# A change to a kernel

A Trainium2 kernel in raw Bass. Each change is traced through the code before it is run; then its result is given, and at the end why.

## The inputs

From the reference program:

~~~python
D_MODEL = 2048
BATCH = 1
SEQ = 256
DEPTH = 1
DEC_BATCH = 1
DEC_SEQ = 512
PAST_LEN = 128
MLA_HEADS = 8
Q_LORA = 512
KV_LORA = 256
QK_NOPE = 128
QK_ROPE = 64
QK_HEAD = QK_NOPE + QK_ROPE
V_HEAD = 128
MLA_WIDTH = MLA_HEADS * V_HEAD
ROPE_THETA = 10000.0
Q_BLOCK = 128
GDN_HEADS = 8
GDN_DK = 128
GDN_DV = 128
GDN_WIDTH = GDN_HEADS * GDN_DV
QKV_GDN = 2 * GDN_HEADS * GDN_DK + GDN_HEADS * GDN_DV
CONV_W = 5
CHUNK = 64
MIX_WIDTH = MLA_WIDTH + GDN_WIDTH
SPLITS = (Q_LORA, KV_LORA, QK_ROPE, QKV_GDN, GDN_WIDTH, GDN_HEADS, GDN_HEADS, GDN_HEADS, GDN_HEADS)
IN_COLS = Q_LORA + KV_LORA + QK_ROPE + QKV_GDN + GDN_WIDTH + 4 * GDN_HEADS
N_EXPERTS = 16
EXPERT_FF = 1024
CAPACITY_FACTOR = 2
EPS = 1e-6
kernel_name = "hybrid_mla_gdn_ec_encoder"
_drawn_inputs = setup_inputs
def setup_inputs(seed: int = 0) -> dict:
    key = jax.random.key(seed)
    ks = jax.random.split(key, 24)
    f32 = jnp.float32
    def nrm(k, shape, scale):
        return jax.random.normal(k, shape, f32) * scale
    def gain(k, n):
        return 1.0 + 0.02 * jax.random.normal(k, (DEPTH, n), f32)
    dt = jnp.exp(jax.random.uniform(ks[12], (2, DEPTH, GDN_HEADS), f32, math.log(1e-3), math.log(1e-1)))
    dt_bias = dt + jnp.log(-jnp.expm1(-dt))
    a_log = jnp.log(jax.random.uniform(ks[13], (2, DEPTH, GDN_HEADS), f32, 1.0, 16.0))
    return {
        "x_prompt": jax.random.normal(ks[0], (BATCH, SEQ, D_MODEL), f32),
        "x_sample": jax.random.normal(ks[1], (DEC_BATCH, DEC_SEQ, D_MODEL), f32),
        "norm1_g": gain(ks[2], D_MODEL),
        "w_in": nrm(ks[3], (DEPTH, D_MODEL, IN_COLS), D_MODEL ** -0.5),
        "q_a_norm_g": gain(ks[4], Q_LORA),
        "w_q_b": nrm(ks[5], (DEPTH, Q_LORA, MLA_HEADS * QK_HEAD), Q_LORA ** -0.5),
        "kv_a_norm_g": gain(ks[6], KV_LORA),
        "w_kv_b": nrm(ks[7], (DEPTH, KV_LORA, MLA_HEADS * (QK_NOPE + V_HEAD)), KV_LORA ** -0.5),
        "q_norm_g": gain(ks[8], QK_HEAD),
        "k_norm_g": gain(ks[9], QK_HEAD),
        "conv_w": nrm(ks[10], (DEPTH, CONV_W, QKV_GDN), CONV_W ** -0.5),
        "a_log_fwd": a_log[0],
        "a_log_bwd": a_log[1],
        "dt_bias_fwd": dt_bias[0],
        "dt_bias_bwd": dt_bias[1],
        "gdn_norm_g": gain(ks[11], GDN_DV),
        "w_o": nrm(ks[14], (DEPTH, MIX_WIDTH, D_MODEL), MIX_WIDTH ** -0.5),
        "norm2_g": gain(ks[15], D_MODEL),
        "w_router": nrm(ks[16], (DEPTH, D_MODEL, N_EXPERTS), D_MODEL ** -0.5),
        "w_gate": nrm(ks[17], (DEPTH, N_EXPERTS, D_MODEL, EXPERT_FF), D_MODEL ** -0.5),
        "w_up": nrm(ks[18], (DEPTH, N_EXPERTS, D_MODEL, EXPERT_FF), D_MODEL ** -0.5),
        "w_down": nrm(ks[19], (DEPTH, N_EXPERTS, EXPERT_FF, D_MODEL), EXPERT_FF ** -0.5),
    }
def setup_inputs(seed=0):
    import zlib
    import numpy as np
    out = dict(_drawn_inputs(seed))
    spreads = {}
    factors = {'norm1_g': 3.309,
     'q_a_norm_g': 8.0,
     'kv_a_norm_g': 8.0,
     'q_norm_g': 8.0,
     'k_norm_g': 8.0,
     'gdn_norm_g': 4.25,
     'norm2_g': 3.691}
    for name, (base, spread) in spreads.items():
        noise = np.random.default_rng([zlib.crc32(name.encode()), seed]).standard_normal(out[name].shape)
        drawn = base * np.exp(spread * noise) if base else spread * noise
        out[name] = __import__('jax').numpy.asarray(drawn.astype(out[name].dtype))
    for name, factor in factors.items():
        out[name] = (out[name] * factor).astype(out[name].dtype)
    return out
~~~

## The kernel

This version passes the check below. Parts that the changes do not touch are left out, as marked.

~~~python
import math
from contextlib import ExitStack
import numpy as np
import concourse.bass as bass
from concourse import mybir
F32 = mybir.dt.float32
U32 = mybir.dt.uint32
ALU = mybir.AluOpType
ACT = mybir.ActivationFunctionType
AX = mybir.AxisListType.X
P = 128
D = 2048
SP_, SS_ = 256, 512
T = SP_ + SS_
NT = T // P
TILES_P = SP_ // P
KD = D // P
QL, KVL, ROPE, NOPE, VH = 512, 256, 64, 128, 128
QH = NOPE + ROPE
HALF = ROPE // 2
# ... lines 21 to 26 left out
NE, FF = 16, 1024
CP, CS = 2 * SP_ // NE, 2 * SS_ // NE
CT = CP + CS
# ... lines 30 to 39 left out
N_PART = 6
# ... lines 41 to 83 left out
class Kernel:
    def __init__(self, nc, a, ctx):
        self.nc, self.a, self.ctx = nc, a, ctx
        self.psum = ctx.enter_context(nc.psum_tensor("psum", [P, 8, 512], F32))
        sb = self.sb
# ... lines 89 to 99 left out
    def sb(self, name, shape, dt=F32, ctx=None):
        return (ctx or self.ctx).enter_context(self.nc.sbuf_tensor(name, shape, dt))
    def sem(self, name, ctx=None):
        return (ctx or self.ctx).enter_context(self.nc.semaphore(name))
# ... lines 104 to 114 left out
    def __init__(self, eng, sem, base=0):
        self.eng, self.sem, self.base, self.n = eng, sem, base, 0
# ... lines 117 to 122 left out
def latents(k):
    nc, a, ps = k.nc, k.a, k.psum
# ... lines 125 to 127 left out
    k.ring = [flat[u // 3][:, 4096 * (u % 3):4096 * (u % 3) + 4096] for u in range(6)]
# ... lines 129 to 131 left out
    k.part = nc.dram_tensor("output_part", [N_PART, P, 512], F32).ap()
    k.wt = nc.dram_tensor("weight_sums", [4, 2, P, H * 512], F32).ap()
    k.slot = [k.wbuf[:, v // 2, H * (v % 2):H * (v % 2) + H, :] for v in range(4)]
    k.s_ring = [k.sem(f"unit_loaded{q}") for q in range(6)]
    k.ring_base = [16 * COMBOS] * 2 + [8 * COMBOS] * 2 + [0] * 2
# ... lines 137 to 140 left out
    sb = lambda n, s: k.sb(n, s, ctx=L)
# ... lines 142 to 145 left out
    k.rows = nc.dram_tensor("gate_rows", [2, NT, H, 2, P], F32).ap()
# ... lines 147 to 165 left out
    with ExitStack() as c:
        sb = lambda n, s: k.sb(n, s, ctx=c)
        sem = lambda n: k.sem(n, c)
# ... lines 169 to 197 left out
        s_first = sem("transpose_constants_loaded")
# ... lines 199 to 203 left out
        s_acc = sem("projection_done")
# ... lines 205 to 212 left out
        s_ga = sem("gate_scalar")
# ... lines 214 to 219 left out
        with block_ctx as block:
            @block.sync
            def _(sp):
# ... lines 223 to 226 left out
                def load_w(g):
                    if g >= 2:
                        sp.wait_ge(s_acc, NT * (g - 1))
# ... lines 230 to 238 left out
                def comb_load(u):
                    q, j, half = u // 4, (u // 2) % 2, u % 2
# ... lines 241 to 246 left out
                def comb_store(lo, hi):
                    for u in range(lo, hi):
                        q, j, half = u // 4, (u // 2) % 2, u % 2
# ... lines 250 to 255 left out
                sp.dma_start(k.square[:], a["square"][:, 0:5 * P]).then_inc(s_first, 16)
                sp.dma_start(n1g[:], a["norm1_g"].rearrange("o (p k) -> p (o k)", k=KD)).then_inc(s_first, 16)
# ... lines 258 to 292 left out
                sp.wait_ge(s_acc, 2 * NT + Z_AT[7, 2] + 1)
# ... lines 294 to 304 left out
            def _(act):
# ... lines 306 to 322 left out
                def latent(u, n):
                    acc = ps[:, u % 3, :]
                    act.wait_ge(s_acc, u + 1)
# ... lines 326 to 338 left out
                    nc.scalar.copy(abr[:, :, :, t], acc[:, NKV:NKV + 32].rearrange("p (k x) -> p k x", k=2)).then_inc(s_lat, 1)
# ... lines 340 to 349 left out
                nc.scalar.activation(gt[:, 1, :], gt[:, 1, :], ACT.Exp, scale=-1.0).then_inc(s_ga, 1)
                nc.scalar.activation(gt[:, 3, :], abr[:, 1].rearrange("p x t -> p (x t)"), ACT.Exp, scale=-1.0).then_inc(s_ga, 1)
                act.wait_ge(s_const, NCONST)
                nc.scalar.activation(alog[:], alog[:], ACT.Exp).then_inc(s_ga, 1)
                act.wait_ge(s_ga, 1)
                nc.scalar.activation(gt[:, 1, :], gt[:, 1, :], ACT.Ln, bias=1.0).then_inc(s_ga, 1)
# ... lines 356 to 363 left out
            def _(dve):
                st = Steps(dve, s_vec)
                st.done(nc.vector.memset(eps_sb[:], EPS))
                dve.wait_ge(s_first, 32)
# ... lines 368 to 387 left out
                def product(p, i):
                    n = Z_AT[p, i]
                    dve.wait_ge(s_acc, 2 * NT + n + 1)
# ... lines 391 to 422 left out
                dve.wait_ge(s_ga, 4)
# ... lines 424 to 491 left out
            def _(pool):
                st = Steps(pool, s_comb)
                for u in range(COMBOS):
                    w = comb[:, u % 2]
                    pool.wait_ge(s_cl[u % 2], 32 * (u // 2 + 1))
                    odd = w.rearrange("p (g h) c -> p g h c", h=2)[:, :, 1]
                    st.done(nc.gpsimd.tensor_tensor(w[:, 0:2], odd, w[:, 0:2], ALU.subtract))
                    st.settle()
                    st.done(nc.gpsimd.tensor_tensor(w[:, 3], w[:, 3], w[:, 0], ALU.subtract))
                    st.settle()
                    st.done(nc.gpsimd.tensor_tensor(w[:, 2], w[:, 2], w[:, 3], ALU.subtract))
            @block.tensor
            def _(pe):
                pe.wait_ge(s_first, 32)
# ... lines 506 to 514 left out
                def project(u, lo=0, hi=KD):
# ... lines 516 to 529 left out
                    if hi == KD:
                        last.then_inc(s_acc, 1)
# ... lines 532 to 553 left out
                def z_product(p, i):
                    n = Z_AT[p, i]
                    tokens = {1: a11, 2: a12, 3: zsum, 4: a22, 5: zsum, 6: zsum, 7: zsum}[p][i]
# ... lines 557 to 574 left out
                    for d in range(HK):
                        last = nc.tensor.matmul(ps[:, n % 3, :], tokens[:, d, :], weights[:, d, :], start=(d == 0), stop=(d == HK - 1))
                    last.then_inc(s_acc, 1)
# ... lines 578 to 594 left out
                    for i in range(3):
                        z_product(p, i)
                pe.wait_ge(s_gv, 7)
                pe.wait_ge(k.s_wa, 32)
# ... lines 599 to 604 stand in the diff
        last = nc.tensor.matmul(ps[:, 5, 0:2 * QH], k.qlT[:, kk, t * P:(t + 1) * P], k.wq[:, kk, :],
                                start=(kk == 0), stop=(kk == 3))
    last.then_inc(s_pq, 1)
    if wait_kv:
        wait_kv()
    for kk in range(2):
        last = nc.tensor.matmul(ps[:, 6, :], k.kvlT[:, kk, t * P:(t + 1) * P], k.wkv[:, kk, :],
                                start=(kk == 0), stop=(kk == 1))
    last.then_inc(s_pkv, 1)
def attention(k):
    nc, a, ps = k.nc, k.a, k.psum
    units = [(h, s, t) for h in range(2) for s in range(2) for t in range(*SEGS[s])]
    NU = len(units)
    N = HP * NU
    BATCHES = ([("q", h, b) for h in range(2) for b in range(2)] + [("k", h, b) for h in range(2) for b in range(2)]
               + [("kr", 0, b) for b in range(2)] + [("qr", 0, b) for b in range(2)])
    NB = len(BATCHES)
    BY_ACT, BY_DVE = (0, 1, 2, 3, 8, 9), (4, 5, 6, 7, 10, 11)
    last_unit = lambda g: max(u for u in range(NU) if 2 * units[u][0] + units[u][1] == g)
    GROUP_END = {last_unit(g): g for g in range(4)}
    with ExitStack() as c:
        sb = lambda n, s: k.sb(n, s, ctx=c)
        sem = lambda n: k.sem(n, c)
        wq, wkv = k.wq, k.wkv
        spare = k.wbuf[:, 1].rearrange("p k n -> p (k n)")
        pT = spare[:, 0:8 * SS_].rearrange("p (b j q) -> p b j q", b=2, j=4)
        qT = spare[:, 8 * SS_:8 * SS_ + 4 * T].rearrange("p (b h t) -> p b h t", b=2, h=2)
        kg = sb("kg", [P, NT, ROPE])
        gain = sb("gain", [P, 2, QH])
        slot = k.wg[:, 1].rearrange("p k n -> p (k n)")
# ... lines 635 to 666 left out
        s_ta = sem("mla_stored_scalar")
# ... lines 668 to 688 left out
        with nc.Block() as block:
            @block.sync
            def _(sp):
                sp.dma_start(gain[:, 0, :], a["q_norm_g"][0].partition_broadcast(P)).then_inc(s_c, 16)
                sp.dma_start(gain[:, 1, :], a["k_norm_g"][0].partition_broadcast(P)).then_inc(s_c, 16)
                sp.dma_start(gcol[:, 0:1], a["q_norm_g"][0, 0:NOPE].rearrange("(p o) -> p o", o=1)).then_inc(s_c, 16)
                sp.dma_start(gcol[:, 1:2], a["k_norm_g"][0, 0:NOPE].rearrange("(p o) -> p o", o=1)).then_inc(s_c, 16)
                def load_w(i):
                    sp.wait_ge(s_pq, i * NT)
                    sp.dma_start(wq[:], wq_d[:, :, i * 2 * QH:(i + 1) * 2 * QH]).then_inc(s_w, 16)
                    sp.wait_ge(s_pkv, i * NT)
                    sp.dma_start(wkv[:], wkv_d[:, :, i * 2 * (NOPE + VH):(i + 1) * 2 * (NOPE + VH)]).then_inc(s_w, 16)
                load_w(1)
                for m in range(3):
                    sp.wait_ge(s_zg, 3 + m + 1)
                    sp.dma_start(k.zs[Z_PAIRS[m][1], :, 0:512], pr[:, m, :]).then_inc(s_out, 16)
                for i in range(HP):
                    if i + 2 < HP:
                        load_w(i + 2)
                    sp.wait_ge(s_mix, 4 * (i + 1))
                    sp.dma_start(k.mix[2 * i:2 * i + 2].rearrange("h p t -> p h t"), mix_sb[:]).then_inc(s_out, 16)
                sp.wait_ge(s_out, HP * 16 + 48)
            @block.tensor
            def _(pe):
                def project(i, t):
                    n = i * NT + t
                    if t == 0:
                        pe.wait_ge(s_w, 32 * (i + 1))
                        if i:
                            pe.wait_ge(s_ta, 6 * i)
# ... lines 719 to 722 left out
                def transposes(i, b):
                    kind, h, half = BATCHES[b]
# ... lines 725 to 730 left out
                    elif i == 0 and b >= 4:
                        pe.wait_ge(s_ta, b - 3)
                    elif i and b < 6:
                        pe.wait_ge(s_ta, 6 * i + b - 1)
                    elif i and b < 10:
                        pe.wait_ge(s_tv, 6 * i + b - 5)
                    elif i:
                        pe.wait_ge(s_ta, 6 * i + b - 5)
# ... lines 739 to 749 left out
                def scores(n):
# ... lines 751 to 753 left out
                    if n % NU == 0:
                        pe.wait_ge(s_ta, 6 * (i + 1))
# ... lines 756 to 787 left out
                def first_qkv(lo, hi):
                    for step in range(lo, min(hi, 2 * KD)):
                        d = step % KD
                        if step == 0:
                            pe.wait_ge(k.s_wg[0], 16)
                            pe.wait_ge(s_ta, 6 * HP)
# ... lines 794 to 838 left out
            def _(dve):
# ... lines 840 to 860 left out
                def store(i, b):
                    kind, h, half = BATCHES[b]
                    dve.wait_ge(s_tp, i * NB + b + 1)
                    cols = slice(3 * half * P, 3 * half * P + 3 * P)
                    if kind == "qr":
                        nc.vector.tensor_copy(qrT[:, i % 2, cols], ps[:, turn_bank(i, b), 0:3 * P]).then_inc(s_tv, 1)
                    else:
                        nc.vector.tensor_scalar(kT[:, i % 2, h, cols], ps[:, turn_bank(i, b), 0:3 * P], gcol[:, 1:2], None, ALU.mult).then_inc(s_tv, 1)
# ... lines 869 to 942 left out
            def _(pool):
                pool.wait_ge(s_c, 64)
                st = Steps(pool, s_pool)
                for i in range(HP):
                    pool.wait_ge(s_sq, i * NT + NT)
                    qr = qraw[:, :, :, NOPE:]
                    st.done(nc.gpsimd.tensor_tensor(qr, qr, bcast(bcast(gain[:, 0, NOPE:], 1, 2), 1, NT), ALU.mult))
                    st.settle()
                    lo, hi = qr[..., 0:HALF], qr[..., HALF:]
                    st.done(nc.gpsimd.tensor_tensor(tmp[:, 0], lo, cos2, ALU.mult))
                    st.done(nc.gpsimd.tensor_tensor(tmp[:, 1], hi, sin2, ALU.mult))
                    st.settle()
                    if i:
                        pool.wait_ge(s_tp, NB * i)
                    st.done(nc.gpsimd.tensor_tensor(qrot[..., 0:HALF], tmp[:, 0], tmp[:, 1], ALU.subtract))
                    st.settle()
                    st.done(nc.gpsimd.tensor_tensor(tmp[:, 0], hi, cos2, ALU.mult))
                    st.done(nc.gpsimd.tensor_tensor(tmp[:, 1], lo, sin2, ALU.mult))
                    st.settle()
                    nc.gpsimd.tensor_tensor(qrot[..., HALF:], tmp[:, 0], tmp[:, 1], ALU.add).then_inc(s_qr, 1)
                    pool.wait_ge(s_qr, i + 1)
            @block.scalar
            def _(act):
# ... lines 966 to 998 left out
                def store(i, b):
                    kind, h, half = BATCHES[b]
                    act.wait_ge(s_tp, i * NB + b + 1)
                    cols = slice(3 * half * P, 3 * half * P + 3 * P)
                    if kind == "q":
                        nc.scalar.activation(qT[:, i % 2, h, cols], ps[:, turn_bank(i, b), 0:3 * P], ACT.Copy, scale=gcol[:, 0:1]).then_inc(s_ta, 1)
                    else:
                        if i:
                            act.wait_ge(s_sc, NU * i)
                        nc.scalar.copy(krT[0:ROPE, 0, cols], ps[0:ROPE, turn_bank(i, b), 0:3 * P])
                        nc.scalar.copy(krT[ROPE:P, 1, cols], ps[ROPE:P, turn_bank(i, b), 0:3 * P]).then_inc(s_ta, 1)
# ... lines 1010 to 1017 left out
                def store_probs(n):
# ... lines 1019 to 1024 left out
                    nc.scalar.copy(pT[:, g % 2, 0:w, q0:q0 + P], ps[:, 2 + n % 2, 0:w * P].rearrange("p (j q) -> p j q", q=P)).then_inc(s_ptc, 1)
# ... lines 1026 to 1073 left out
def deltanet(k):
    nc, a, ps = k.nc, k.a, k.psum
# ... lines 1076 to 1080 left out
    with ExitStack() as c:
        sb = lambda n, s: k.sb(n, s, ctx=c)
        sem = lambda n: k.sem(n, c)
# ... lines 1084 to 1167 left out
        part = [(pre, y)[o // 3][:].rearrange("p b n -> p (b n)")[:, 512 * (o % 3):512 * (o % 3) + 512] for o in range(N_PART)]
# ... lines 1169 to 1179 left out
        with nc.Block() as block:
            @block.sync
            def _(sp):
# ... lines 1183 to 1236 left out
            def _(pe):
# ... lines 1238 to 1288 left out
                def gram(i, r):
# ... lines 1290 to 1298 left out
                    for x in range(2):
                        tiles = group_tiles(2 * r + x)
                        for d in range(2):
                            cols = slice(tiles[d] * P, tiles[d] * P + P)
# ... lines 1303 to 1361 left out
                def output(i):
                    pe.wait_ge(s_on, i + 1)
                    pe.wait_ge(s_oc, (i + 1) * NG)
                    for b in range(4):
                        h, half = b // 2, b % 2
# ... lines 1367 to 1395 left out
                def round_(i, r):
                    c, more = 2 + r, i + 1 < HP
                    a, b = IN_LEVEL[r]
                    for lv in range(1, LV + 1):
                        at = (a + b) * (lv - 1)
# ... lines 1401 to 1456 left out
            def _(act):
                st = Steps(act, s_act)
                act.wait_ge(s_vec, 3)
                def copy_tile(i, c):
# ... lines 1461 to 1467 left out
                    nc.scalar.copy(pre[:, c % 2, 2 + SP_ + 4:2 + SP_ + 4 + SS_], ps[:, b, 0:SS_]).then_inc(s_copied, 1)
                    act.wait_ge(s_proj, n + 1)
                    nc.scalar.copy(pre[:, c % 2, 2:2 + SP_], ps[:, b + 1, 0:SP_]).then_inc(s_pre, 1)
                def silu(i, c):
# ... lines 1472 to 1482 left out
                    nc.scalar.activation(dst[:, SP_:T], y[:, c % 2, SP_ + 4:SP_ + 4 + SS_], ACT.Silu).then_inc(s_silu, 1)
# ... lines 1484 to 1499 left out
                def store_kv(i, b):
# ... lines 1501 to 1503 left out
                    nc.scalar.copy(dst[:, t:t + 2].rearrange("p t h c -> p (t h c)"), ps[:, bank, :]).then_inc(s_kvc, 1)
# ... lines 1505 to 1511 left out
                def vectors(i, g):
# ... lines 1513 to 1524 left out
                    row = rows[:, x, :, 0]
                    nc.scalar.activation(row, row, ACT.Exp).then_inc(s_eg, 1)
                def store_inverse(i, r, x):
                    act.wait_ge(s_tr[x], i * 3 + r + 1)
                    nc.scalar.copy(tinv[:, x].rearrange("p n c -> p (n c)"), ps[:, x, :]).then_inc(s_t[x], 1)
                def scan(i, g, part):
                    x, tiles = g % 2, group_tiles(g)
                    z = 4 + 2 * x
                    if part == 1:
                        act.wait_ge(s_vn, i * NG + g + 1)
                        nc.scalar.copy(vn[:].rearrange("p n c -> p (n c)"), ps[:, z + 1, :]).then_inc(s_vc, 1)
# ... lines 1536 to 1545 left out
                def store_output(i):
                    for b in range(4):
                        h, half = b // 2, b % 2
                        act.wait_ge(s_ot, i * 4 + b + 1)
                        dst = mix_sb[:, h] if i + 1 < HP else k.mixT[:, 2 * H - 2 + h]
                        nc.scalar.copy(dst[:, 3 * half * P:3 * (half + 1) * P], ps[:, 4 + b, 0:3 * P]).then_inc(s_om, 1)
# ... lines 1552 to 1627 left out
            def _(dve):
# ... lines 1629 to 1728 left out
                def copy_part(o):
# ... lines 1730 to 1732 left out
                    nc.vector.tensor_copy(part[o], ps[:, 2 + o % 2, :]).then_inc(s_pa, 1)
# ... lines 1734 to 1778 left out
            def _(pool):
# ... lines 1780 to 1828 left out
                for i in range(HP):
# ... lines 1830 to 1833 left out
                    for r in range(3):
# ... lines 1835 to 1839 left out
                        if r == 1 and i + 1 == HP:
                            pool.wait_ge(k.s_mix, 32)
                            for even, odd in PAIRS:
                                o = k.mixT[:, 0:H, odd * P:(odd + 1) * P]
                                nc.gpsimd.tensor_tensor(o, k.mixT[:, 0:H, even * P:(even + 1) * P], o, ALU.subtract).then_inc(s_convv, 1)
# ... lines 1845 to 1847 left out
def output_and_route(k):
    nc, a, ps = k.nc, k.a, k.psum
    R = k.route_ctx = k.ctx.enter_context(ExitStack())
    k.idx = k.sb("idx", [NE, CT], U32, R)
    k.idx_row = k.sb("idx_row", [1, NE * CT], U32, R)
    k.vals = k.sb("top_vals", [NE, CT], F32, R)
    k.idxf = k.sb("top_idx", [NE, CT], F32, R)
    k.s_ix = k.sem("indices_ready", R)
    k.x2 = k.sb("x2", [P, NT, D], F32, R)
# ... lines 1857 to 1863 stand in the diff
    UNIT = [u // 2 for u in range(24)] + [10, 11] + list(range(12, 22))
    PRODUCTS += [(p, j, 2) for p in (2, 6, 5, 3, 7, 4) for j in range(2)]
    NU = len(PRODUCTS)
    NV = UNIT[-1] + 1
    last_use = [max(u for u in range(NU) if UNIT[u] == v) for v in range(NV)]
# ... lines 1869 to 1880 left out
    with ExitStack() as c:
        sb = lambda n, s, dt=F32: k.sb(n, s, dt, c)
        sem = lambda n: k.sem(n, c)
        mixT, wo = k.mixT, k.wo
        x2 = k.x2
        xn = sb("xn", [P, 2, D])
        xnT = [k.mixT[:, :, t * P:(t + 1) * P] for t in ORDER]
        part = xn[:].rearrange("p b d -> p (b d)")[:, 0:N_PART * 512].rearrange("p (o c) -> p o c", c=512)
        sums = k.slot[3].rearrange("p q n -> p (q n)").rearrange("p (b x q c) -> p b x q c", b=2, x=2, q=H)
# ... lines 1890 to 1903 left out
        affT = sb("affT", [NE, T])
        left = sb("left", [NE, 2, SS_])
        vals, idxf = k.vals, k.idxf
        idx = k.idx
        idx_d = nc.dram_tensor("selected", [NE, CT], U32).ap()
# ... lines 1909 to 1911 left out
        s_acc = sem("output_projected")
        s_x2 = sem("residual_added")
# ... lines 1914 to 1919 left out
        s_td = sem("xnT_stored_vector")
        s_ta = sem("xnT_stored_scalar")
        s_lg = sem("logits")
        s_lm = sem("logit_max")
        s_le = sem("logit_exp")
        s_af = sem("affinity")
        s_at = sem("affinity_transposed")
        s_atc = sem("affinity_stored")
        s_xg = sem("last_tile_gained")
# ... lines 1929 to 1934 stand in the diff
            @block.sync
            def _(sp):
                def load_w(v):
                    u = UNIT.index(v)
                    p, j, _ = PRODUCTS[u]
                    if v >= 3:
                        sp.wait_ge(s_acc, last_use[v - 3] + 1)
# ... lines 1942 to 1945 left out
                    sp.dma_start(k.slot[v % 3], src).then_inc(s_w[v % 3], 16)
                def first_unit(u):
                    for x, src in enumerate(gate_unit(a, 0, u)):
                        sp.dma_start(k.ring[u][:, 2 * FF * x:2 * FF * x + 2 * FF], src).then_inc(k.s_ring[u], 16)
                def rows_out(o):
                    t = ORDER[o]
                    sp.wait_ge(s_x2, done_at[o] + 1)
                    sp.dma_start(k.y_rows(t), x2[:, t, :]).then_inc(s_out, 16)
                def indices_out(n, part):
                    sp.wait_ge(s_sel, n)
                    sp.dma_start(idx_d[:, part], idx[:, part]).then_inc(k.s_ga, 16)
                    sp.wait_ge(k.s_ga, 32 * n - 16)
                    sp.dma_start(k.idx_row.rearrange("o (e t) -> o e t", e=NE)[:, :, part],
                                 idx_d[:, part].unsqueeze(0)).then_inc(k.s_ga, 16)
# ... lines 1960 to 1965 left out
                sp.dma_start(part, k.part.rearrange("o p n -> p o n")).then_inc(k.s_mix, 16)
# ... lines 1967 to 1985 left out
                for v in range(NV - 3, NV):
                    sp.wait_ge(s_acc, last_use[v] + 1)
# ... lines 1988 to 1993 left out
            def _(pe):
                def accumulate(u):
# ... lines 1996 to 1999 left out
                    if u >= 3:
                        pe.wait_ge(s_x2, u - 2)
                    for q in range(NEAR if u < 2 else 0, H):
# ... lines 2003 to 2006 left out
                        if q == H - 1:
                            last.then_inc(s_acc, 1)
# ... lines 2009 to 2014 left out
                def transposes(o, b):
                    if b == 0:
                        pe.wait_ge(s_xn, o + 1)
                    if o:
                        pe.wait_ge((s_td, s_ta)[b % 2], 2 * o - 1 + b // 2)
# ... lines 2020 to 2023 left out
                def router(o, b):
                    if o == 0 and b == 0:
                        pe.wait_ge(s_r, 48)
                    elif b == 0:
                        pe.wait_ge(s_le, o)
                        if affinities[o]:
                            pe.wait_ge(s_atc, affinities[o])
                    pe.wait_ge((s_td, s_ta)[b % 2], 2 * o + 1 + b // 2)
# ... lines 2032 to 2036 left out
                def affinity(o):
                    pe.wait_ge(s_af, o + 1)
                    if o < NT - 1:
                        pe.wait_ge(s_le, routers[o])
# ... lines 2041 to 2043 left out
                def last_transposes(p):
                    j = SLICES[p]
                    pe.wait_ge(s_xg, p + 1)
                    pe.wait_ge((s_td, s_ta)[j % 2], 2 * (NT - 1) - 1 + j // 2)
# ... lines 2048 to 2051 left out
                def last_router(p):
                    if p == 0:
                        pe.wait_ge(s_x2, NU - 1)
                    if p < 3:
                        pe.wait_ge(s_ta, 2 * (NT - 1) + p + 1)
                    else:
                        pe.wait_ge(s_td, 2 * (NT - 1) + 1)
# ... lines 2059 to 2064 left out
                for u in range(NU):
# ... lines 2066 to 2073 left out
                affinity(NT - 1)
                pe.wait_ge(s_xn, NT)
                for b in range(4):
                    for j in range(4):
# ... lines 2078 to 2083 stand in the diff
                st.done(nc.vector.memset(eps_sb[:], EPS))
                def add(u):
                    p, j, i = PRODUCTS[u]
                    even, odd = PAIRS[i]
# ... lines 2088 to 2091 left out
                    if u:
                        dve.wait_ge(s_x2, u)
                    st.settle()
                    dve.wait_ge(s_acc, u + 1)
                    bank = ps[:, u % 3, :]
                    both = x2[:, odd, :].rearrange("p (h s c) -> p s h c", h=2, s=2)[:, j]
                    left, right = slice(512 * j, 512 * j + 512), slice(1024 + 512 * j, 1536 + 512 * j)
# ... lines 2099 to 2108 left out
                    last.then_inc(s_x2, 1)
                def add_part(u):
# ... lines 2111 to 2113 left out
                    dve.wait_ge(s_x2, u + 1)
# ... lines 2115 to 2141 left out
                def store(o):
                    for b in (0, 2):
                        dve.wait_ge(s_tp, 4 * o + b + 1)
                        nc.vector.tensor_copy(xnT[o][:, 4 * b:4 * b + 4, :], ps[:, 3 + b, :].rearrange("p (k c) -> p k c", k=4)).then_inc(s_td, 1)
                def softmax(o):
# ... lines 2147 to 2156 left out
                    dve.wait_ge(s_le, o + 1)
# ... lines 2158 to 2164 left out
                def top(c0, S, v0, lo, hi):
                    for r in range(lo, hi):
# ... lines 2167 to 2170 left out
                        st.done(nc.vector.max_index(idx[:, v0 + 8 * r:v0 + 8 * r + 8], v, src))
                        st.done(nc.vector.match_replace(o, v, src, -1.0))
                        st.settle()
                def gain(u):
# ... lines 2175 to 2177 left out
                    dve.wait_ge(s_x2, u + 1)
# ... lines 2179 to 2182 left out
                for u in range(NU):
# ... lines 2184 to 2186 left out
                    if u >= NU - 4:
# ... lines 2188 to 2193 left out
                        sum4(0)
                        sum4(1)
                    if u == 16:
                        sum2(2)
# ... lines 2198 to 2203 stand in the diff
                        norm(done_at.index(u))
                    if u in AFFINITY:
                        store_affinity(AFFINITY[u])
                    if u == 29:
                        dve.wait_ge(s_atc, NT - 2)
                        top(SP_, SS_, 0, 0, 3)
                    if u == 30:
                        top(SP_, SS_, 0, 3, 6)
                    if u == 31:
                        top(SP_, SS_, 0, 6, CS // 8)
                        nc.vector.tensor_copy(idxf[:, 0:CS], idx[:, 0:CS]).then_inc(s_sel, 1)
# ... lines 2215 to 2218 left out
                j = SLICES[3]
                nc.vector.tensor_copy(xgT[:, 4 * j:4 * j + 4, :].rearrange("p k c -> p (k c)"), ps[:, 3 + j, :]).then_inc(s_td, 1)
                softmax(NT - 1)
                store_affinity(NT - 1)
# ... lines 2223 to 2228 stand in the diff
                st = Steps(act, s_act, k.act_steps)
                act.wait_ge(s_vec, 1)
                def square(u):
                    t, j = FINAL[u]
                    act.wait_ge(s_x2, u + 1)
# ... lines 2234 to 2243 left out
                def store(o):
                    for b in (1, 3):
                        act.wait_ge(s_tp, 4 * o + b + 1)
                        nc.scalar.copy(xnT[o][:, 4 * b:4 * b + 4, :], ps[:, 3 + b, :].rearrange("p (k c) -> p k c", k=4)).then_inc(s_ta, 1)
                def exponent(o):
# ... lines 2249 to 2251 left out
                    nc.scalar.activation(aff[:, t, :], logits(o), ACT.Exp, bias=lmax[:, t:t + 1],
                                         accum_out=lsum[:, t:t + 1], **scale).then_inc(s_le, 1)
                def store_last(p):
                    j = SLICES[p]
                    act.wait_ge(s_tp, 4 * (NT - 1) + p + 1)
                    nc.scalar.copy(xgT[:, 4 * j:4 * j + 4, :].rearrange("p k c -> p (k c)"), ps[:, 3 + j, :]).then_inc(s_ta, 1)
# ... lines 2258 to 2264 left out
                for u in range(NU):
                    if u in TURN:
                        store(TURN[u])
                    if u == NU - 1:
                        for p in range(3):
# ... lines 2270 to 2275 stand in the diff
                        rms(done_at.index(u))
                rms(NT - 1)
                norm_last()
                exponent(NT - 1)
# ... lines 2280 to 2296 stand in the diff
        gate = sb("gate", [P, G])
        gates = sb("gates", [P, G, NE])
        quarter = sb("quarter_rows", [P, G, NE], U32)
        sq = sb("scatter_rows", [P, G], U32)
        rep = sb("replicated", [NE, 2, G, J, 32])
        s_w = k.s_ring
        s_u = sem("unit_used")
        s_ix, s_ga = k.s_ix, k.s_ga
        s_tx = sem("routes_transposed")
        s_xa = sem("tokens_picked_scalar")
        s_xd = sem("tokens_picked_vector")
# ... lines 2308 to 2311 left out
        s_h = sem("hidden")
        s_gc = sem("gate_column")
# ... lines 2314 to 2318 left out
        down_d = a["w_down"][0].rearrange("e (k p) n -> e p k n", p=P)
        y_s = a["y_sample"][0].rearrange("t (j c) -> (t j) c", j=J)
        y_p = a["y_prompt"][0].rearrange("t (j c) -> (t j) c", j=J)
        loaded = lambda e, w: k.ring_base[w % RING] + e * 64 + 32 * (w // RING + 1)
# ... lines 2323 to 2334 stand in the diff
                def room(e, w):
                    wait_apart(sync, s_u, used(e, w) - RING, k)
                    wait_apart(sync, s_w[w % RING], loaded(e, w) - 32, k)
                def load_up(ex, e, w0, u0=0):
                    for u in range(u0, 8):
                        w = w0 + u
                        if w >= RING:
                            room(e, w)
                        for x, d in enumerate((gate_d, up_d)):
                            src = d[bass.ds(ex, 1), :, 2 * u:2 * u + 2, :].rearrange("o p k f -> (o p) (k f)")
                            sync.dma_start(ring[w % RING][:, 2 * FF * x:2 * FF * x + 2 * FF], src).then_inc(s_w[w % RING], 16)
                def load_down(ex, e, w0):
                    for q in range(4):
                        w = w0 + q
                        room(e, w)
                        for x in range(2):
                            src = down_d[bass.ds(ex, 1), :, 2 * q + x, :].rearrange("o p n -> (o p) n")
                            sync.dma_start(ring[w % RING][:, D * x:D * x + D], src).then_inc(s_w[w % RING], 16)
                load_up(0, 0, 0, PRELOADED)
                with sync.Fori(0, NE - 1) as e:
                    load_up(e + 1, e, 8)
                    load_down(e, e, 16)
                load_down(NE - 1, NE - 1, 8)
            @block.tensor
            def _(pe):
                def transpose_h(ex):
                    pe.wait_ge(s_h, ex + 1)
                    for b in range(2):
# ... lines 2363 to 2377 stand in the diff
                            q = 2 * u + kk
                            for g in range(G):
                                for j in range(J):
                                    last = nc.tensor.matmul(ps[32 * j:32 * j + 32, g, :].rearrange("p (x n) -> p x n", x=2),
                                                            xeT[:, half, q, 32 * g:32 * g + 32], m[:, :, kk, 256 * j:256 * j + 256],
                                                            start=(q == 0), stop=(q == KD - 1))
                        last.then_inc(s_u, 1)
                def down(ex, e, w0):
                    pe.wait_ge(s_ha, ex + 1)
                    pe.wait_ge(s_hd, ex + 1)
                    for u in range(4):
                        w = w0 + u
                        pe.wait_ge(s_w[w % RING], loaded(e, w))
                        m = ring[w % RING].rearrange("p (k n) -> p k n", k=2)
                        for kk in range(2):
                            f = 2 * u + kk
                            for g in range(G):
                                if f == 0:
                                    pe.wait_ge(s_ye, ex * G + g + 1)
                                for j in range(J):
# ... lines 2398 to 2410 stand in the diff
                        up(e + 1, e, 8, 1 - x)
                        transpose_h(e)
                        down(e, e, 16)
                up(NE - 1, NE - 2, 8, 1)
                transpose_h(NE - 2)
                down(NE - 2, NE - 2, 16)
                transpose_h(NE - 1)
                down(NE - 1, NE - 1, 8)
            @block.scalar
# ... lines 2420 to 2426 stand in the diff
                def silu(ex, gates_used):
# ... lines 2428 to 2434 stand in the diff
                    for x in range(2):
                        e = pair * 2 + x
                        pick_tokens(e + 2, x)
                        store_h(e)
                        act.wait_ge(s_th, e * 2 + 2)
                        silu(e + 1, used(e, 15))
                store_h(NE - 2)
                act.wait_ge(s_th, 2 * NE - 2)
                silu(NE - 1, used(NE - 2, 15))
                store_h(NE - 1)
# ... lines 2445 to 2451 stand in the diff
                def multiply(ex, ups_used):
                    dve.wait_ge(s_u, ups_used)
                    dve.wait_ge(s_sg, ex + 1)
                    nc.vector.tensor_tensor(h[:], h[:], ps[:, 0:G, 256:512], ALU.mult).then_inc(s_h, 1)
                def output(ex, e, w0):
                    dve.wait_ge(s_ye, ex * G + G)
                    nc.vector.tensor_copy(gate[:].unsqueeze(2), gates[:, :, bass.ds(ex, 1)]).then_inc(s_gc, 1)
                    dve.wait_ge(s_gc, ex + 3)
                    dve.wait_ge(s_free, ex + 1)
                    dve.wait_ge(s_u, used(e, w0 + 3))
                    for g in range(G):
                        nc.vector.tensor_scalar(ye[:, g, :], ps[:, 3 + g, :], gate[:, g:g + 1], None, ALU.mult).then_inc(s_ye, 1)
# ... lines 2464 to 2476 stand in the diff
                        e = pair * 2 + x
                        pick_tokens(e + 2, x)
                        store_h(e)
                        multiply(e + 1, used(e, 15))
                        output(e, e, 16)
                store_h(NE - 2)
                multiply(NE - 1, used(NE - 2, 15))
                output(NE - 2, NE - 2, 16)
                store_h(NE - 1)
                output(NE - 1, NE - 1, 8)
            @block.gpsimd
# ... lines 2488 to 2494 stand in the diff
                    for g in range(G):
                        wait_apart(pool, s_ye, ex * G + G + g + 1, k)
                        nc.gpsimd.indirect_dma_start(y_s if 32 * g < CS else y_p, bass.IndirectOffsetOnAxis(ap=sq[:, g:g + 1], axis=0),
                                                     ye[:, g, :], None, compute_op=ALU.add).then_inc(s_sc, 16)
# ... lines 2499 to 2505 stand in the diff
                    for x in range(2):
                        e = pair * 2 + x
                        pool.wait_ge(s_u, e * UNITS + 8)
                        pick_tokens(e + 2, x)
                        scatter(e, e)
                scatter(NE - 2, NE - 2)
                scatter(NE - 1, NE - 1)
# ... lines 2513 to 2515 left out
_OUTS = {"y_prompt": (1, SP_, D), "y_sample": (1, SS_, D)}
# ... lines 2517 to 2534 left out
~~~

## The check

Each version is built for the chip and then run in the instruction-level simulator with its race detector on. The run must end, and the outputs must be finite and agree with the reference within bounds. A version can fail by a data race, a semaphore race, a deadlock, NaN or inf, wrong values, a read of memory that it has not written, or a refusal by the build. The simulator fills memory that was never written with NaN and refuses most reads of bytes that still belong to an earlier tile.

## Change 1, to the kernel above

~~~diff
--- before.py
+++ after.py
@@ -599,6 +599,25 @@
                 project_mla(k, 0, k.s_pq, k.s_pkv)
                 for d in range(Z_STAYED):
                     nc.tensor.matmul(ps[:, 3, :], a22[0][:, d, :], b21[:, d, :], start=(d == 0), stop=False)
+PICKED = (slice(0, 32), slice(32, CS), slice(CS, CT))
+HEAD = 3
+def pick(k, eng, copy, row, ex, half, lo, hi):
+    for t in range(lo, hi):
+        n, cols = (SS_, slice(SP_, T)) if t < CS else (SP_, slice(0, SP_))
+        at = row[0:1, t:t + 1] if ex is None else row[0:1, bass.ds(ex * CT + t, 1)]
+        r = eng.value_load(at, min_val=0, max_val=n - 1)
+        last = copy(k.xeT[:, half, :, t:t + 1], k.mixT[:, :, cols][:, :, bass.ds(r, 1)])
+    return last
+def expert_unit(k, u, groups):
+    m = k.ring[u].rearrange("p (x k f) -> p x k f", x=2, k=2)
+    for kk in range(2):
+        q = 2 * u + kk
+        for g in groups:
+            for j in range(4):
+                last = k.nc.tensor.matmul(k.psum[32 * j:32 * j + 32, g, :].rearrange("p (x n) -> p x n", x=2),
+                                          k.xeT[:, 0, q, 32 * g:32 * g + 32], m[:, :, kk, 256 * j:256 * j + 256],
+                                          start=(q == 0), stop=(q == KD - 1))
+    return last
 def project_mla(k, t, s_pq, s_pkv, wait_kv=None):
     nc, ps = k.nc, k.psum
     for kk in range(4):
@@ -1857,7 +1876,11 @@
     for u, (even, odd) in enumerate(PAIRS):
         k.ring[3 + u] = k.x2[:, even:odd + 1].rearrange("p t d -> p (t d)")
     k.s_ga = k.sem("indices_in_row", R)
+    k.s_first = k.sem("first_tokens_picked", R)
+    k.xeT = k.slot[3].rearrange("p q n -> p (q n)")[:, 0:2 * KD * CT].rearrange("p (b k t) -> p b k t", b=2, k=KD)
     GR = 4
+    BY_POOL, BY_ACT, BY_DVE = (0, 43), (43, 55), (55, CS)
+    SUMS_READ = 32
     ORDER = [3, 5, 2, 4, 0, 1]
     SLICES = [2, 3, 0, 1]
     PRODUCTS = [(p, j, i) for p in (7, 6, 5, 3, 4, 2) for j in range(2) for i in range(2)]
@@ -1929,6 +1952,7 @@
         s_sel = sem("selected")
         s_vec = sem("route_vector_step")
         s_act = k.s_act
+        ALL_TURNED = 2 * (NT - 1) + 3 + 4
         loads_to = lambda v: 16 * (v // 3 + (1 if v % 3 == 2 else 2))
         rows_to = 16 * (HP - 1 + N_PART)
         with nc.Block() as block:
@@ -2078,6 +2102,22 @@
                         m = 4 * b + j
                         last = nc.tensor.transpose(ps[:, 3 + b, j * P:(j + 1) * P], xn[:, 0, m * P:(m + 1) * P], k.ident)
                     last.then_inc(s_tp, 1)
+                pe.wait_ge(k.s_first, 3)
+                pe.wait_ge(s_x2, NU - 2)
+                pe.wait_ge(s_le, NT)
+                for u in range(HEAD):
+                    pe.wait_ge(k.s_ring[u], k.ring_base[u] + 32)
+                    expert_unit(k, u, (0, 1))
+            @block.gpsimd
+            def _(pool):
+                pool.wait_ge(s_sel, 1)
+                pool.wait_ge(s_acc, SUMS_READ)
+                pool.wait_ge(s_td, 8)
+                pool.wait_ge(s_ta, 8)
+                pick(k, pool, nc.gpsimd.tensor_copy, idx, None, 0, *BY_POOL).then_inc(k.s_first, 1)
+                pool.wait_ge(s_sel, 2)
+                pool.wait_ge(s_ta, ALL_TURNED)
+                pick(k, pool, nc.gpsimd.tensor_copy, idx, None, 0, CT - 10, CT).then_inc(k.s_first, 1)
             @block.vector
             def _(dve):
                 st = Steps(dve, s_vec)
@@ -2198,6 +2238,12 @@
                         sum1(2)
                     if u == 27:
                         sum4(2)
+                    if u == NU - 3:
+                        dve.wait_ge(s_sel, 1)
+                        dve.wait_ge(s_acc, SUMS_READ)
+                        dve.wait_ge(s_ta, 8)
+                        dve.wait_ge(s_td, 8)
+                        pick(k, dve, nc.vector.tensor_copy, idx, None, 0, *BY_DVE).then_inc(k.s_first, 1)
                     if u in ROUTE:
                         softmax(ROUTE[u])
                     if u in done_at[0:NT - 1]:
@@ -2223,6 +2269,9 @@
                 dve.wait_ge(s_atc, NT)
                 top(0, SP_, CS, 0, CP // 8)
                 nc.vector.tensor_copy(idxf[:, CS:CT], idx[:, CS:CT]).then_inc(s_sel, 1)
+                dve.wait_ge(s_sel, 2)
+                dve.wait_ge(s_ta, ALL_TURNED)
+                pick(k, dve, nc.vector.tensor_copy, idx, None, 0, CS, CS + 11).then_inc(k.s_first, 1)
             @block.scalar
             def _(act):
                 act.preload_act_table_set(TABLES)
@@ -2270,6 +2319,12 @@
                             store_last(p)
                     if u in FINAL:
                         square(u)
+                    if u == NU - 3:
+                        act.wait_ge(s_sel, 1)
+                        act.wait_ge(s_acc, SUMS_READ)
+                        act.wait_ge(s_td, 8)
+                        act.wait_ge(s_ta, 8)
+                        pick(k, act, nc.scalar.copy, idx, None, 0, *BY_ACT).then_inc(k.s_first, 1)
                     if u in ROUTE:
                         exponent(ROUTE[u])
                     if u in done_at[0:NT - 1]:
@@ -2280,17 +2335,18 @@
                 for b in range(4):
                     act.wait_ge(s_tp, 4 * NT + b + 1)
                     nc.scalar.copy(xnT[NT - 1][:, 4 * b:4 * b + 4, :], ps[:, 3 + b, :].rearrange("p (k c) -> p k c", k=4)).then_inc(s_ta, 1)
+                act.wait_ge(s_sel, 2)
+                act.wait_ge(s_ta, ALL_TURNED)
+                pick(k, act, nc.scalar.copy, idx, None, 0, CS + 11, CS + 22).then_inc(k.s_first, 1)
 def moe(k):
     nc, a, ps = k.nc, k.a, k.psum
     UNITS, RING = 12, 6
     G, J = CT // 32, 4
-    PICKED = (slice(0, 32), slice(32, CS), slice(CS, CT))
     with ExitStack() as c:
         sb = lambda n, s, dt=F32: k.sb(n, s, dt, c)
         sem = lambda n: k.sem(n, c)
         ring = k.ring
-        xeT = sb("xeT", [P, 2, KD, CT])
-        tokens = [k.mixT[:, :, SP_:T], k.mixT[:, :, SP_:T], k.mixT[:, :, 0:SP_]]
+        xeT = k.xeT
         h = sb("h", [P, G, FF // J])
         hT = sb("hT", [P, FF // P, CT])
         ye = sb("ye", [P, G, D // J])
@@ -2323,12 +2379,6 @@
         hidden = lambda b: hT[:].rearrange("p (j b) (g t) -> p b g j t", b=2, t=32)[:, b]
         turned = lambda b: ps[:, 6 + b, 0:G * P].rearrange("p (g j t) -> p g j t", g=G, j=J)
         used = lambda e, w: e * UNITS + w + 1
-        def pick(eng, copy, which, ex, half):
-            part, n = PICKED[which], SP_ if which == 2 else SS_
-            for t in range(part.start, part.stop):
-                r = eng.value_load(k.idx_row[0:1, bass.ds(ex * CT + t, 1)], min_val=0, max_val=n - 1)
-                last = copy(xeT[:, half, :, t:t + 1], tokens[which][:, :, bass.ds(r, 1)])
-            return last
         with nc.Block() as block:
             @block.sync
             def _(sync):
@@ -2363,15 +2413,14 @@
                         for g in range(G):
                             last = nc.tensor.transpose(ps[:, 6 + b, g * P:(g + 1) * P], h[:, g, b * P:(b + 1) * P], k.ident)
                         last.then_inc(s_th, 1)
-                def up(ex, e, w0, half):
-                    for u in range(8):
+                def up(ex, e, w0, half, u0=0):
+                    for u in range(u0, 8):
                         w = w0 + u
-                        if u == 0:
-                            pe.wait_ge(s_xa, ex + 1)
-                            pe.wait_ge(s_xd, ex + 1)
-                            pe.wait_ge(s_ga, ex + 65)
-                            if w0:
-                                pe.wait_ge(s_h, ex)
+                        if u == 0 and w0:
+                            pe.wait_ge(s_xa, ex)
+                            pe.wait_ge(s_xd, ex)
+                            pe.wait_ge(s_ga, ex + 64)
+                            pe.wait_ge(s_h, ex)
                         pe.wait_ge(s_w[w % RING], loaded(e, w))
                         m = ring[w % RING].rearrange("p (x k f) -> p x k f", x=2, k=2)
                         for kk in range(2):
@@ -2398,13 +2447,16 @@
                                     last = nc.tensor.matmul(ps[32 * j:32 * j + 32, 3 + g, :], hT[:, f, 32 * g:32 * g + 32],
                                                             m[:, kk, 512 * j:512 * j + 512], start=(f == 0), stop=(f == 7))
                         last.then_inc(s_u, 1)
+                pe.wait_ge(k.s_first, 6)
+                for u in range(HEAD):
+                    expert_unit(k, u, (2,)).then_inc(s_u, 1)
+                up(0, 0, 0, 0, HEAD)
                 pe.wait_ge(s_gc, 1)
                 for which in range(2):
                     for g in range(G):
-                        last = nc.tensor.transpose(ps[:, 0, (which * G + g) * NE:(which * G + g + 1) * NE],
+                        last = nc.tensor.transpose(ps[:, 3, (which * G + g) * NE:(which * G + g + 1) * NE],
                                                    rep[:, which, g].rearrange("e j t -> e (j t)"), k.ident[0:NE, 0:NE])
                 last.then_inc(s_tx, 1)
-                up(0, 0, 0, 0)
                 with pe.Fori(0, NE // 2 - 1) as pair:
                     for x in range(2):
                         e = pair * 2 + x
@@ -2420,7 +2472,7 @@
             def _(act):
                 act.preload_act_table_set("silu_and_others")
                 def pick_tokens(ex, half):
-                    pick(act, nc.scalar.copy, 0, ex, half).then_inc(s_xa, 1)
+                    pick(k, act, nc.scalar.copy, k.idx_row, ex, half, PICKED[0].start, PICKED[0].stop).then_inc(s_xa, 1)
                 def store_h(ex):
                     act.wait_ge(s_th, ex * 2 + 1)
                     nc.scalar.copy(hidden(0), turned(0)).then_inc(s_ha, 1)
@@ -2428,7 +2480,6 @@
                     act.wait_ge(s_u, gates_used)
                     nc.scalar.activation(h[:], ps[:, 0:G, 0:256], ACT.Silu).then_inc(s_sg, 1)
                 act.wait_ge(s_ga, 64)
-                pick_tokens(0, 0)
                 pick_tokens(1, 1)
                 silu(0, 8)
                 with act.Fori(0, NE // 2 - 1) as pair:
@@ -2445,7 +2496,7 @@
             @block.vector
             def _(dve):
                 def pick_tokens(ex, half):
-                    pick(dve, nc.vector.tensor_copy, 1, ex, half).then_inc(s_xd, 1)
+                    pick(k, dve, nc.vector.tensor_copy, k.idx_row, ex, half, PICKED[1].start, PICKED[1].stop).then_inc(s_xd, 1)
                 def store_h(ex):
                     dve.wait_ge(s_th, ex * 2 + 2)
                     nc.vector.tensor_copy(hidden(1), turned(1)).then_inc(s_hd, 1)
@@ -2464,13 +2515,13 @@
                 for j in range(J):
                     nc.vector.tensor_scalar(rep[:, 0, :, j, :], k.idxf[:].rearrange("e (g t) -> e g t", t=32), float(J), float(j), ALU.mult, ALU.add)
                 nc.vector.tensor_copy(rep[:, 1], bcast(k.vals[:].rearrange("e (g t) -> e g t", t=32), 2, J)).then_inc(s_gc, 1)
+                dve.wait_ge(s_ga, 64)
+                pick_tokens(1, 1)
                 dve.wait_ge(s_tx, 1)
-                nc.vector.tensor_copy(quarter[:].rearrange("p g e -> p (g e)"), ps[:, 0, 0:G * NE])
-                nc.vector.tensor_copy(gates[:].rearrange("p g e -> p (g e)"), ps[:, 0, G * NE:2 * G * NE]).then_inc(s_gc, 1)
+                nc.vector.tensor_copy(quarter[:].rearrange("p g e -> p (g e)"), ps[:, 3, 0:G * NE])
+                nc.vector.tensor_copy(gates[:].rearrange("p g e -> p (g e)"), ps[:, 3, G * NE:2 * G * NE]).then_inc(s_gc, 1)
+                dve.wait_ge(s_gc, 2)
                 dve.sem_inc(s_ye, G)
-                dve.wait_ge(s_ga, 64)
-                pick_tokens(0, 0)
-                pick_tokens(1, 1)
                 multiply(0, 8)
                 with dve.Fori(0, NE // 2 - 1) as pair:
                     for x in range(2):
@@ -2488,7 +2539,7 @@
             def _(pool):
                 pool.sem_inc(s_free, 1)
                 def pick_tokens(ex, half):
-                    pick(pool, nc.gpsimd.tensor_copy, 2, ex, half).then_inc(s_ga, 1)
+                    pick(k, pool, nc.gpsimd.tensor_copy, k.idx_row, ex, half, PICKED[2].start, PICKED[2].stop).then_inc(s_ga, 1)
                 def scatter(ex, before):
                     nc.gpsimd.tensor_copy(sq[:].unsqueeze(2), quarter[:, :, bass.ds(ex, 1)]).then_inc(s_ix, 1)
                     pool.wait_ge(s_ix, before + 1)
@@ -2499,7 +2550,6 @@
                     pool.wait_ge(s_sc, ex * 16 * G + 16 * G)
                     pool.sem_inc(s_free, 1)
                 pool.wait_ge(s_ga, 64)
-                pick_tokens(0, 0)
                 pick_tokens(1, 1)
                 pool.wait_ge(s_gc, 2)
                 with pool.Fori(0, NE // 2 - 1) as pair:
~~~

### Trace

1. The hunks in order.
 - New module-level `PICKED`, `HEAD = 3`, `pick` and `expert_unit`. They read a row of indices and `k.mixT`, write `k.xeT`, and run matmuls into banks `groups`.
 - Route setup: `k.s_first`; `k.xeT` on `k.slot[3]`; ranges (0,43), (43,55), (55,64); `SUMS_READ = 32`; `ALL_TURNED = 2*5+3+4 = 17`.
 - Route PE tail: waits on `k.s_first` 3, `s_x2` 34, `s_le` 6 and the ring, then three units into banks 0 and 1.
 - Route Pool block: two picks, each adding 1 to `k.s_first`.
 - Route Vector and Scalar: one pick each at u = 33 and one at the end, each adding 1.
 - moe: `xeT` buffer removed, group 2 of the head run there, gate transposes moved from bank 0 to bank 3, `pick_tokens(0, 0)` removed, `up` waits lowered by one.

2. Does the view fit? CT = 96 and KD = 16, so 2*16*96 = 3072 floats. A slot holds 8*512 = 4096. It fits. moe gives up a 12 KiB buffer, so space does not grow there.

3. Do the picks cover every token of expert 0? Phase one gives 0..42, 43..54 and 55..63. Phase two gives CS..74 (Vector), 75..85 (Scalar) and 86..95 (Pool). All 96 are written once, into disjoint columns. The indices come from `idx` row 0, partition 0, which is expert 0.

4. Are the indices ready? `s_sel` becomes 1 at Vector's u = 31 copy, after `top` has settled, and 2 after `top(0, SP_, CS, ...)`. That second `top` writes idx columns 64..95, while phase-one reads stop at 63. No overlap.

5. Are the tokens ready? `ORDER = [3, 5, 2, 4, 0, 1]`, so orders 0..3 are the sample tiles. Each gives 2 to `s_td` and 2 to `s_ta`; 8 of each covers columns 256..767. For the prompt tiles, `s_ta` goes 10 (orders 0..4), 13 (`store_last`), 17 (last tile), so 17 is the final value. Vector's store of order 4 was waited for by PE in `router` before the last transposes, which Scalar's stores follow. This closes.

6. Is slot 3 free? `sums` shares it, and its readers stand in left-out lines. The waits ask for `s_acc >= 32`. The printed lines do not decide whether product 31 is the last reader. `load_w` uses only `k.slot[v % 3]`, so it never loads slot 3.

7. Are banks 0 and 1 free for the head? Products 33, 34, 35 use banks 0, 1, 2. `s_x2 >= 34` alone would leave product 34 in bank 1. Earlier on the same queue, however, `last_router` has `pe.wait_ge(s_x2, NU - 1)`, which is 35, so both adds are done. `s_le >= 6` covers the last exponent's read of the logits. Affinity's bank is not printed.

8. Accumulation: each (g, j) pair owns one bank × quadrant and all 512 columns, with `start` at q = 0 only. Units 0..2 give q = 0..5, and moe continues with u = 3. By the Trainium skill's PSUM page the first-matmul flag clears only that bank × quadrant, so groups do not disturb one another. Group 2 starts in moe, in bank 2, after the block has ended.

9. moe counts: three increments from the head plus five from `up(0,0,0,0,HEAD)` make `s_u` 8, matching `silu(0, 8)` and `multiply(0, 8)`. `up(1, ...)` asks `s_xa >= 1`, `s_xd >= 1`, `s_ga >= 65`, met by the single `pick_tokens(1, 1)`. Middle trip, ex = 5: five picks (1..5) give 5 and 69. Last, ex = 15: 15 and 79. `room(0, 6)` asks `s_u >= 1`, which comes only after unit 0's third group, so ring[0] is not overwritten early.

10. Gates in bank 3: the first `down` writes it after `s_ye >= 1`, and `dve.sem_inc(s_ye, G)` follows `dve.wait_ge(s_gc, 2)`. Closed. Vector waits for `s_tx` after its own picks, and of Vector's work in moe PE's transposes wait only for `s_gc` 1. No cycle.

11. Which increments can meet `pe.wait_ge(k.s_first, 3)`? Six increments exist: P1, V1, A1 in phase one, P2, V2, A2 in phase two. The intended three are P1, V1, A1.
 - P2 follows P1 in Pool's program. It needs `s_sel` 2, which Vector gives after V1, and `s_ta` 17, which Scalar gives after A1. P2 is behind all three.
 - V2 needs `s_sel` 2 (Vector itself) and `s_ta` 17 (Scalar, past A1). Nothing there names P1.
 - A2 needs the same two. Nothing names P1.

12. Does some other path tie V2 or A2 to Pool? `s_ta` 17 needs Scalar's last stores, which wait for `s_tp` 4*NT+4. PE gives those before its wait on `k.s_first`. `s_sel` 2 needs `s_atc` and `top`, fed by PE and Scalar. Pool's only increments in the block are on `k.s_first`, and nobody but PE waits on that. P1 is therefore unordered with V2 and A2.

13. A concrete order: Pool is still inside its 43 value loads and copies. V1 and A1 give 2. PE finishes the last transposes, Scalar stores them, Vector finishes `top`, and V2 with 11 picks gives 3. PE passes. `expert_unit(k, u, (0, 1))` then reads tokens 0..63 of `k.xeT` while Pool may not have written up to 42. That would also be a data race on slot 3. Pool's share is the largest, 43 against 12 and 9, so this is not merely formal. moe's wait for 6 is a full total and is sound.

14. Weighing: on every schedule the wait for 3 can be met by different sets of increments, and no printed line orders Pool's first pick before the second picks of Vector and Scalar. The data race is a consequence of the same wait and depends on the same missing order. The unseen readers of `sums` remain a smaller doubt. The forecast is a semaphore race on `k.s_first`; a pass remains possible only if the detector follows the actual timing and Pool happens to finish early.

Verdict before the run: it fails with a semaphore race (chance of passing: 21 in 100).

### Result

The version failed with a semaphore race.

~~~text
SemaphoreRace: Activation (I-14312) increments semaphore 219:first_tokens_picked from 4 to 5 and is not ordered after PE (I-12249)'s wait for it >= 3, which can be met by Pool (I-12988) (incremented it to 3) and also by this update: on hardware the wait may pass after either.
~~~

## Trying a fix

Steps 11 to 13 found this: Activation (I-14312) is A2, raising semaphore 219 from 4 to 5; Pool (I-12988) is P1, and PE (I-12249) holds the wait for 3. V2 has the same gap. Both need all three first picks counted before them; P2 already has that.

~~~diff
--- before.py
+++ after.py
@@ -2272,4 +2272,5 @@
                 dve.wait_ge(s_sel, 2)
                 dve.wait_ge(s_ta, ALL_TURNED)
+                dve.wait_ge(k.s_first, 3)
                 pick(k, dve, nc.vector.tensor_copy, idx, None, 0, CS, CS + 11).then_inc(k.s_first, 1)
             @block.scalar
@@ -2338,4 +2339,5 @@
                 act.wait_ge(s_sel, 2)
                 act.wait_ge(s_ta, ALL_TURNED)
+                act.wait_ge(k.s_first, 3)
                 pick(k, act, nc.scalar.copy, idx, None, 0, CS + 11, CS + 22).then_inc(k.s_first, 1)
 def moe(k):
~~~

Only P1, V1 and A1 can now make the count 3, for PE and for the two new waits alike, and every later increment follows all three. P1 needs nothing that follows the new waits, so no cycle forms, and the total stays 6. The remaining risk is a second fault hidden behind the first: the moe head, the moved gate transposes, or a left-out user of bank 0, bank 1 or slot 3. A pass is likely. Chance of passing: 83 in 100.

The patched version passed the check.

The run confirms that with both waits in place the check no longer meets the race; the patched version was not run on a chip, and neither wait was tested alone. The patch cures the fault but orders more than the data need: Vector's and Scalar's prompt picks, in columns of their own, now wait for Pool's 43 sample picks, an overlap given up. Counting the second phase on a separate semaphore, with a wait for each of the two in moe, would keep it.

## Why change 1 failed

The rule behind the message: an increment that a `wait_ge` did not count is safe if ordered after the wait or after all the increments that it counted; here, where each adds 1, one without such an order can stand in for a counted one. Before the change, expert 0's picks counted on `s_xa`, `s_xd` and `s_ga`, each raised by one engine's picks.

A chip can be harmed: by the Trainium skill's architecture page engines synchronise only through semaphores, so PE could read unwritten `k.xeT` columns.

The trace in hindsight. Step 11 decided it, with step 12 excluding any hidden tie to Pool. Recounted, these hold: 43 + 12 + 9 = 64 sample tokens, 11 + 11 + 10 = 32 prompt tokens, six increments, `s_ta` 10 + 3 + 4 = 17. Step 6 left the readers of `sums` open and step 7 the bank of `affinity`, both in left-out lines. Step 7 also relies on `last_router` being called earlier, whose call is not printed. The patched version keeps those lines, and its run passed the check. The data race of step 13 has the same cause and goes with it. In the failing run Pool's first pick did make the count 3, as the message shows, so the check went by the order and not by that run's timing, and the way to a pass that step 14 kept open was closed.

To carry over. When a wait asks for only a part of a semaphore's total, check for every increment that it does not count that it is ordered after all the increments that it counts, or after the wait itself.
